# A change to a kernel

A Trainium2 kernel in Tile. Each change is traced through the code before it is run; then its result is given, and at the end why.

## The inputs

From the reference program:

~~~python
D_MODEL = 1024
BATCH = 1
SEQ = 256
DEPTH = 2
CTX_LEN = 256
GRID_W = 64
HEAD_DIM = 64
ROPE_BASE = 10000.0
EPS = 1e-6
CHUNK = 128
D_RET = D_MODEL // 2
D_MLSTM = D_MODEL // 2
H_RET = D_RET // HEAD_DIM
H_MLSTM = D_MLSTM // HEAD_DIM
CONV_W = 3
AB_IN = 4 * D_RET + 4 * D_MLSTM + 4 * H_MLSTM
AB_SPLITS = tuple(int(s) for s in np.cumsum([D_RET] * 4 + [D_MLSTM] * 4))
H_ATTN = D_MODEL // HEAD_DIM
H_KV = 4
GQA_G = H_ATTN // H_KV
WINDOW = 128
BLK = 128
ATTN_IN = D_MODEL + 2 * H_KV * HEAD_DIM
D_FF = ((8 * D_MODEL // 3 + 255) // 256) * 256
N_MIXERS = 2
N_LAYERS_A = (DEPTH + 1) // 2
N_LAYERS_B = DEPTH // 2
N_MOD = 6
MLA_HEADS = 16
Q_LORA = 512
KV_LORA = 256
QK_NOPE = 64
QK_ROPE = 32
V_HEAD = 64
ROPE_THETA = 10000.0
Q_BLOCK = 128
MASK_VALUE = -1e30
GDN_HEADS = 8
GDN_DK = 128
GDN_DV = 128
CONV_K = 4
CHUNK_2 = 64
D_FF_2 = 2816
N_EXPERTS = 8
TOP_K = 2
D_FF_EXPERT = 1408
MLA_IN = Q_LORA + KV_LORA + QK_ROPE
_drawn_inputs = setup_inputs
def setup_inputs(seed=0):
    out = dict(first_inputs(seed))
    for name, value in second_inputs(seed + 1).items():
        if name != "x":
            out[name + "_2"] = value
    return out
def setup_inputs(seed=0):
    import zlib
    import numpy as np
    out = dict(_drawn_inputs(seed))
    spreads = {}
    factors = {'norm_w': 3.653,
     'ret_norm_w': 6.27,
     'mlstm_conv_b': 8.0,
     'mlstm_norm_w': 8.0,
     'attn_q_norm_w': 8.0,
     'attn_k_norm_w': 8.0,
     'attn_sink': 8.0,
     'norm_mix_2': 2.932,
     'mla_q_norm_2': 7.936,
     'mla_kv_norm_2': 3.218,
     'gdn_out_norm_2': 10.787,
     'norm_ffn_2': 8.0}
    for name, (base, spread) in spreads.items():
        noise = np.random.default_rng([zlib.crc32(name.encode()), seed]).standard_normal(out[name].shape)
        drawn = base * np.exp(spread * noise) if base else spread * noise
        out[name] = __import__('jax').numpy.asarray(drawn.astype(out[name].dtype))
    for name, factor in factors.items():
        out[name] = (out[name] * factor).astype(out[name].dtype)
    return out
~~~

## The kernel

This version passes the check below. Parts that the changes do not touch are left out, as marked.

~~~python
import itertools
import math
from contextlib import ExitStack
import numpy as np
import concourse.bass as bass
import concourse.tile as tile
from concourse import mybir
F32 = mybir.dt.float32
FR = mybir.dt.float32r
I32 = mybir.dt.int32
U32 = mybir.dt.uint32
AF = mybir.ActivationFunctionType
# ... lines 13 to 15 left out
P = 128
D = 1024
KD = 8
SEQ = 256
EPS = 1e-6
RSQRT_MAGIC = 1597463007.0
RAW_BUFS = 8
LOOK = 3
WBUFS = 4
# ... lines 25 to 30 stand in the diff
PI32 = 3.1415925
def _cols(a):
    return np.asarray(a).reshape(-1, P).T
def _rep(a):
    a = np.asarray(a).reshape(1, -1)
    return np.broadcast_to(a, (P, a.shape[1]))
def _wblock(w, k0, kn, c0, cn):
    b = w[k0 * P:(k0 + kn) * P, c0:c0 + cn]
    return b.reshape(kn, P, cn).transpose(1, 0, 2).reshape(P, kn * cn)
def _gu(w, k0, kn, g0, u0, n):
    g = w[k0 * P:(k0 + kn) * P, g0:g0 + n].reshape(kn, P, n)
    u = w[k0 * P:(k0 + kn) * P, u0:u0 + n].reshape(kn, P, n)
# ... lines 43 to 48 stand in the diff
    while n < dff:
        s = min(256, dff - n)
        if s == 256:
            t += [_gu(w, 0, 4, n, dff + n, 256), _gu(w, 4, 4, n, dff + n, 256)]
        else:
# ... lines 54 to 60 left out
def _pack_ab_in(w):
# ... lines 62 to 64 left out
    g = np.zeros((D, P), w.dtype)
    for q, ty in enumerate((0, 2, 1, 3)):
        g[:, 32 * q:32 * q + 8] = w[:, 4096 + 8 * ty:4096 + 8 * ty + 8]
    return (feat(0) + feat(512) + feat(1536) + feat(3584) + tok(1024) + [_wblock(g, 0, 8, 0, P)]
            + feat(2048) + feat(2560) + tok(3072))
def host_packs(i):
# ... lines 71 to 78 stand in the diff
    w = f["ffn_w_in"][0]
    p["ffn0_in"] = [_gu(w, 0, 8, P * j, 2816 + P * j, P) for j in range(22)]
    w = f["ffn_w_out"][0]
    p["ffn0_out"] = [_wblock(w, 11 * fh + k0, kn, 512 * n, 512)
                     for fh in range(2) for n in range(2) for k0, kn in FF0_SPLITS]
    w = f["attn_w_in"][0]
    p["attn_in"] = [_wblock(w, 4 * kh, 4, 512 * n, 512) for n in (2, 0, 1) for kh in range(2)]
    w = f["attn_w_out"][0].reshape(2, 2, 4, 64, D).transpose(0, 2, 1, 3, 4).reshape(D, D)
# ... lines 87 to 92 left out
    w = f["mla_w_kvb_2"][0].reshape(256, 16, 2, 64).transpose(0, 2, 1, 3).reshape(256, 2048)
# ... lines 94 to 108 left out
def _ada_b(i):
    return np.concatenate([np.asarray(i["ada_b"]), np.asarray(i["ada_b_2"])], axis=0)
def host_vecs(i):
    f = {k: np.asarray(v) for k, v in i.items()}
    gb = np.zeros((P, 1), np.float32)
# ... lines 114 to 120 stand in the diff
        "gate_b": gb,
        "conv_w": _cols(f["mlstm_conv_w"]), "conv_b": _cols(f["mlstm_conv_b"]),
        "mix_w": np.concatenate([_cols(f["ret_norm_w"]), _cols(f["mlstm_norm_w"])], axis=1),
        "qn": _rep(f["attn_q_norm_w"]), "kn": _rep(f["attn_k_norm_w"]), "sink": _rep(f["attn_sink"]),
        "mla_qn": _cols(f["mla_q_norm_2"]), "mla_kvn": _cols(f["mla_kv_norm_2"]),
        "gconv_w": _cols(f["gdn_conv_w_2"]), "gdn_on": _cols(f["gdn_out_norm_2"]),
        "a_log": _rep(f["gdn_a_log_2"]), "dt_bias": _rep(f["gdn_dt_bias_2"]),
        "ada_b": _cols(_ada_b(i)),
        "router": f["moe_w_router_2"][0].reshape(8, P, 8).transpose(1, 0, 2).reshape(P, 64),
    }
def weight_order(where, part):
    n = lambda pack: range(len(where[pack]))
    down = lambda pack: [(pack, i, where[pack][i][1] // D) for i in n(pack)]
    up = lambda pack, k=4: [(pack, i, k) for i in n(pack)]
    if part == "m0":
        first = [("ab_in", i, 8, k0) for k0 in (0, 4) for i in AB_ORDER[:FIRST]]
# ... lines 137 to 152 left out
def both(*pieces):
    return [(pc, h) for pc in pieces for h in range(2)]
PARTS = ("m0", "f0", "m1", "f1", "m2", "f2", "m3", "f3")
AB_ORDER = (*range(4), 8, 9, *range(4, 8), *range(10, 17))
def host_consts():
    f = np.float32
    r = np.arange(P)
    sel = np.zeros((P, 2), f)
# ... lines 161 to 163 left out
    rows = np.repeat(np.arange(4, dtype=f), 64)
    colp = np.tile(np.arange(64, dtype=f), 4)
    inv = (f(10000.0) ** (-np.arange(16, dtype=f) / f(16))).astype(f)
    ang = np.concatenate([rows[:, None] * inv, colp[:, None] * inv], axis=1).astype(f)
    cos, sin = np.cos(ang).astype(f), np.sin(ang).astype(f)
    rot = np.zeros((P, P), f)
# ... lines 170 to 175 left out
    for m in (2, 4, 8, 16, 32, 64, 128):
        same = (r[:, None] // m) == (r[None, :] // m)
        masks.append((same & ((r[:, None] // (m // 2)) % 2 == 1) & ((r[None, :] // (m // 2)) % 2 == 0)).astype(f))
    ident = np.eye(P, dtype=f)
    lower = np.where(r[None, :] <= r[:, None], f(0), neg)
    return {
        "cc": {"ident": ident, "sel": sel},
        "c0": {"d": (np.arange(384)[None, :] - P - r[:, None]).astype(f),
               "cosT": np.tile(cos.T, (4, 1)), "sinT": np.tile(sin.T, (4, 1)), "rot": rot},
        "c1": {"cos_tok": cos.reshape(2, P, 32).transpose(1, 0, 2).reshape(P, 64),
               "sin_tok": sin.reshape(2, P, 32).transpose(1, 0, 2).reshape(P, 64),
               "win_mask": np.concatenate([lower, np.where(r[None, :] >= r[:, None], f(0), neg)], axis=1)},
        "c2": {"inv_freq": _rep(inv), "causal": lower},
        "c3": {"tri_incl": (r[:, None] <= r[None, :]).astype(f), "ones": np.ones((P, P), f),
               "lvl1T": masks[0].T},
        "c5": {"lvl": np.concatenate(masks[1:], axis=1)},
        "c4": {"tri_strict": (r[:, None] < r[None, :]).astype(f), "iota": _rep(r.astype(f)),
               "sel8": (r[:, None] % 32 == np.arange(8)[None, :]).astype(f)},
    }
def _offsets(arrs):
    o, n = [], 0
    for a in arrs:
        o.append((n, a.shape[1]))
        n += a.shape[1] * P
    return o, n
def host_arrays(inputs):
    packs = host_packs(inputs)
    arrays, where = {}, {}
    for name, tiles in packs.items():
        where[name], _ = _offsets(tiles)
        arrays["w_" + name] = np.concatenate([np.ascontiguousarray(t).reshape(-1) for t in tiles])
    cols = {}
    for group, d in (("vecs", host_vecs(inputs)), *host_consts().items()):
        at = 0
        for k, a in d.items():
            cols[k] = (group, at, a.shape[1])
# ... lines 212 to 218 stand in the diff
    arrays["fnorm"] = np.ascontiguousarray(_rep(inputs["final_norm_2"]))
    return arrays, where
class Route:
    E = 8
    def __init__(self, k, job, A, B):
# ... lines 224 to 228 left out
        router = k.col("router", 0, 8 * E).rearrange("p (k e) -> p k e", e=E)
        self.ar = k.t(k.const, [P, 8, 32], "cs0")
        nc.gpsimd.memset(self.ar, 0.0)
        nc.vector.tensor_tensor(out=self.ar[:, :, 0:E], in0=router, in1=A[:, :, 0:1].to_broadcast([P, 8, E]), op=ALU.mult)
        pb, self.br = k.ps()[:, :E], k.t(pool, [P, E], "br")
        for c in range(8):
            nc.tensor.matmul(pb, B[:, c, 0:1].to_broadcast([P, P]), router[:, c], start=c == 0, stop=c == 7)
        nc.scalar.copy(self.br, pb)
        self.logits = [None, None]
    def turn(self, b, sT):
# ... lines 239 to 242 left out
        pt = [k.ps().rearrange("p (c t) -> p c t", c=4) for _ in range(2)]
        for c in range(8):
            nc.tensor.transpose(pt[c // 4][:, c % 4], job.s[b][:, P * c:P * c + P], k.ident)
        other = nc.vector.tensor_copy if b else nc.scalar.copy
        other(sT[:, 4:8], pt[1])
        self.turned = nc.scalar.copy(sT[:, 0:4], pt[0])
        self.sT = sT
    def score(self, b):
        k, nc, sT = self.k, self.k.nc, self.sT
        other = nc.vector.tensor_copy if b else nc.scalar.copy
        pa, acc = k.ps()[:, :P], k.w512(P)
        for c in range(8):
            g = c % 4
            nc.tensor.matmul(pa[32 * g:32 * g + 32, :], self.ar[:, c], sT[:, c], start=c < 4, stop=c >= 4)
        done = other(acc, pa)
# ... lines 258 to 260 left out
        nc.tensor.matmul(self.logits[b], acc, k.col("sel8", 0, self.E), start=True, stop=True)
    def choose(self, b):
        k, E = self.k, self.E
        vec = k.nc.vector
        T = lambda n, w=E, bufs=1: k.t(self.pool, [P, w], n, bufs=bufs)
        lg, eq, ix = (T(n) for n in ("lg", "eq", "ix"))
        one1, one2 = (T(n, bufs=2) for n in ("one1", "one2"))
        m1, m2, i1, w1, w2 = (k.tiny(1) for _ in range(5))
        io = k.col("iota", 0, E)
# ... lines 270 to 289 left out
    def place(self, b):
        k, sel, pe = self.k, self.sel, self.k.nc.tensor
        pc = k.ps()[:, :self.E]
# ... lines 293 to 336 left out
class Norm:
# ... lines 338 to 343 left out
        self.hi, self.lo, self.f, self.room = [None] * n, [None] * n, {}, None
# ... lines 345 to 352 left out
    def step(self, b, i):
        k, nc, x = self.k, self.k.nc, self.xs[b]
        if i <= self.SQ1:
# ... lines 356 to 358 left out
            self.squared = nc.scalar.activation(k.w512(), x[:, 512 * h:512 * h + 512], AF.Square,
                                                accum_out=self.ss[b][:, h:h + 1])
# ... lines 361 to 381 left out
class Kern:
# ... lines 383 to 387 left out
        self.const = pool("const")
        self.wp = pool("wp")
        self.small = pool("small")
        self.gate = pool("gate")
# ... lines 392 to 406 left out
    def t(self, pool, shape, tag, dt=F32, bufs=1):
        return pool.tile(shape, dt, tag=tag, name=self.uid(tag), bufs=bufs)
    def w512(self, n=512, dt=F32):
        pool, bufs = self.tmp
        return self.t(pool, [P, 512], "w512", dt, bufs)[:, :n]
    def w1k(self, pool, bufs=2):
# ... lines 413 to 415 left out
    def ps(self):
        return self.t(self.psp, [P, 512], "ps", bufs=8)
# ... lines 418 to 422 left out
    def col(self, name, i=0, n=1):
        g, at, _ = self.where["cols"][name]
        return self.grp[g][:, at + i:at + i + n]
    def raw(self, pack, i, c0, c1):
        o, w = self.where[pack][i]
        if self.loan and self.at + len(self.ready) >= self.loan[0]:
            t = self.loan.pop()()
            if len(self.loan) == 1:
                self.loan = []
        else:
            t = self.t(self.wp, [P, 1024], "raw", bufs=RAW_BUFS)
        t = t[:, :c1 - c0]
        self.nc.sync.dma_start(t, self.d["w_" + pack][o:o + P * w].rearrange("(p w) -> p w", p=P)[:, c0:c1])
        return t
    def split(self, src, hi, lo):
        self.first = self.nc.scalar.copy(hi, src)
        self.nc.vector.tensor_tensor(out=lo, in0=src, in1=hi.bitcast(F32), op=ALU.subtract)
    def wk(self, pack, i, k, lo=0, hi=None):
        n = self.where[pack][i][1] // k
        step = max(1, 1024 // n)
        for k0 in range(lo, hi or k, step):
# ... lines 444 to 449 left out
    def ahead(self, n):
        while len(self.ready) < n and self.at + len(self.ready) < len(self.order):
# ... lines 452 to 457 left out
            hi = self.t(pool, [P, 1024], "whi", FR, bufs=bufs)[:, :w]
            lo = self.t(pool, [P, 1024], "wlo", FR, bufs=bufs)[:, :w]
# ... lines 460 to 528 left out
    def rms(self, x, dim, junk):
        ss = self.tiny(1)
        self.nc.scalar.activation(junk, x, AF.Square, accum_out=ss)
        self.nc.gpsimd.tensor_scalar(ss, ss, 1.0 / dim, EPS, ALU.mult, ALU.add)
        return self.rsqrt(ss, 1)
    def head_r(self, xs, H, dim, mult, eps):
        n = len(xs)
        v = self.tiny(n * H)
        for i, x in enumerate(xs):
            sq = self.w512(H * dim).rearrange("p (h e) -> p h e", h=H)
# ... lines 539 to 552 left out
            self.nc.scalar.activation(self.tiny(1), self.one, func)
    def setup(self):
        nc = self.nc
        for name in ("vecs", "cc"):
            self.group(name, self.const, nc.sync)
# ... lines 558 to 634 stand in the diff
                nc.scalar.copy(m[pc, v][:, 512 * h:512 * h + 512], pg)
            return
        pt = self.ps()[:, 0:8].rearrange("p (j v) -> p j v", v=2)
        for j in range(4):
# ... lines 639 to 647 stand in the diff
        return Norm(self, x, [b // 2 for b in range(blocks)], A, B)
    def parts(self):
        if not self.hl:
            self.hl = [self.t(self.hp, [P, 2, 8, P], n, FR) for n in ("hi", "lo")]
        return self.hl
    def norm_h(self, job):
        job.tiles = self.parts()
        for z, t in zip((job.hi, job.lo), job.tiles):
# ... lines 656 to 659 left out
    def xT(self, s, g, A, B, v, hi=None, lo=None):
        nc = self.nc
        pt = self.ps()
        for j in range(4):
            c = 4 * g + j
            nc.tensor.transpose(pt[:, P * j:P * j + P], s[:, P * c:P * c + P], self.ident)
        f = self.w512().rearrange("p (j t) -> p j t", j=4)
        for j in range(4):
            c = 4 * g + j
            a, bb = A[:, c, v:v + 1], B[:, c, v:v + 1]
            if j % 2:
                nc.scalar.activation(f[:, j], pt[:, P * j:P * j + P], AF.Identity, bias=bb, scale=a)
                if hi is not None:
                    self.split(f[:, j - 1:j + 1], hi[:, c - 1:c + 1], lo[:, c - 1:c + 1])
# ... lines 674 to 676 left out
    def resid(self, x, gate, h, psum, eng=None):
        s = slice(512 * h, 512 * h + 512)
        t = self.w512()
        self.nc.vector.tensor_tensor(out=t, in0=psum, in1=gate[:, s], op=ALU.mult)
        return (eng or self.nc.vector).tensor_tensor(out=x[:, s], in0=x[:, s], in1=t, op=ALU.add)
    def down_mm(self, a, KC, k, w, acc, b, hs=(0, 1)):
# ... lines 683 to 685 left out
    def lead(self, a, pack, begun, pool=None):
        if pool:
            self.tail = pool, pack, (8 - TAIL) * D
        ws = (w for i in range(len(self.where[pack])) for w in self.wk(pack, i, 2))
        begun += [[], ws, [[self.ps() for _ in range(2)]]]
        for k in range(8 - TAIL):
            look, self.look = self.look, LOOK if pool else 0
            begun[0].append(next(ws))
# ... lines 694 to 696 left out
    def down(self, a, KC, pack, gate, job, early, pool, first=None, begun=None):
        self.tail = pool, pack, (KC - TAIL) * D
        if KC == 8:
            lead, ws, acc = begun
        else:
            acc = [[self.ps() for _ in range(2)]]
            kn = [w // D for _, w in self.where[pack]]
            ws = (w for i, n in enumerate(kn) for w in self.wk(pack, i, n))
        acc.append([self.ps() for _ in range(2)])
# ... lines 706 to 739 left out
    def ffn(self, mods, pack, job, nxt):
        nc = self.nc
        with ExitStack() as es:
# ... lines 743 to 753 left out
            late = None
            self.table(AF.Silu, job.squared)
            for j in range(11):
# ... lines 757 to 763 left out
                late = lambda j=j, a=a: turn(j, a)
# ... lines 765 to 772 left out
        acc = [self.ps()[:, :n] for _ in blks]
# ... lines 774 to 839 left out
    def mixer0(self, mods):
# ... lines 841 to 843 left out
        with ExitStack() as es:
# ... lines 845 to 847 left out
            with ExitStack() as es2:
                hp = self.pool(es2, "l0h")
                hi = self.t(hp, [P, 8, 512], "h_hi", FR)
                lo = self.t(hp, [P, 8, 512], "h_lo", FR)
                xq = [self.t(keep, [P, 2, D], z) for z in ("q", "k")]
                xn = [xq[b // 2][:, b % 2] for b in range(4)]
                junk = mix[0].rearrange("p (u b) h e -> p u (b h e)", u=2)
# ... lines 855 to 871 left out
                def modulate(cs):
                    A, B = mods[1], mods[0]
# ... lines 874 to 893 left out
                with ExitStack() as es3:
                    rows = self.mlstm_rows(*gates, keep, self.pool(es3, "l0g"))
# ... lines 896 to 911 left out
    def feat(self, h, i, acc=None, lo=0, hi=8, side={}):
        acc = acc or [self.ps() for _ in range(2)]
# ... lines 914 to 920 left out
        for b, acc in enumerate(self.proj(h, "ab_in", base, 512, range(4))):
            self.nc.scalar.copy(dst[:, b, :, 0:64], acc.rearrange("p (h e) -> p h e", h=8))
    def retention(self, h, keep, hp, gt, mix, begun):
# ... lines 924 to 927 left out
        for name, base in (("q", 0), ("k", 2)):
            dst = self.t(keep, [P, 4, 512], name)
# ... lines 930 to 945 left out
        def head(hd):
            lgf, lgb = self.col("lg", hd), self.col("lg", 8 + hd)
            T = self.t(hp, [P, 2, 384], "rT", bufs=2)
# ... lines 949 to 966 left out
            for s in range(4):
                nt = 256 if s < 2 else 512
                pS = p01[:, 256 * s:256 * s + 256] if s < 2 else self.ps()
# ... lines 970 to 973 left out
                else:
                    tt = T[:, :, SL[s % 2]]
                    o, pS = (z.rearrange("p (a t) -> p a t", a=2) for z in (o, pS))
# ... lines 977 to 1000 left out
        pg = self.ps()
# ... lines 1002 to 1007 left out
    def mlstm_in(self, h, keep, turn):
        vec, act = self.nc.vector, self.nc.scalar
        qk = []
        for ci, name in enumerate(("q", "k")):
            dst = self.t(keep, [P, 4, 512], name)
# ... lines 1013 to 1073 left out
    def mlstm(self, q_, k_, mv, rows, mix, mp, side, half):
# ... lines 1075 to 1077 left out
        idr = self.t(mp, [64, 64], "idr", FR)
# ... lines 1079 to 1082 left out
        def weights(hd, dr):
            rw = 32 * dr + hd
# ... lines 1085 to 1104 left out
        def weigh(W, pieces, p01, pS):
            blk = {(b, b): P * b for b in range(4)}
# ... lines 1107 to 1116 left out
        def apply(hd, dr, W, blk):
            rw = 32 * dr + hd
# ... lines 1119 to 1127 left out
            dst = mix[:, :, hd]
# ... lines 1129 to 1134 left out
        def scores(hd, W):
# ... lines 1136 to 1138 left out
            pS = [p01[:, 0:256], p01[:, 256:512], self.ps(), self.ps()]
# ... lines 1140 to 1213 left out
    def attn1(self, mods, job):
        nc = self.nc
        vec, act, pe, gp = nc.vector, nc.scalar, nc.tensor, nc.gpsimd
        with ExitStack() as es:
# ... lines 1218 to 1234 left out
            def rope(x, out, name, b, H):
                C, S = tab[name]
                f = lambda z: z.rearrange("p h (a j) -> p h a j", a=2)
                bc = lambda z: z[:, b].unsqueeze(1).to_broadcast([P, H, 2, 32])
# ... lines 1239 to 1242 left out
            with ExitStack() as es2:
                hp = self.pool(es2, "ath")
# ... lines 1245 to 1249 left out
                for z, n in ((job.hi, "hi"), (job.lo, "lo")):
                    z[:] = [t for u in range(2) for t in
                            self.t(hp, [P, 2, 8, P], n, FR, bufs=2).rearrange("p b k t -> b p k t")]
                h = job.hi, job.lo
# ... lines 1254 to 1258 left out
                hp = self.pool(es2, "ath2")
                qT = self.t(pool, [P, 16, 256], "qT", FR)
                kT, kl = (self.t(pool, [P, 4, 512], n, FR) for n in ("kT", "kl"))
                def keys():
# ... lines 1263 to 1265 left out
                    for b in range(4):
                        act.copy(v[:, b], accs[b][:, 256:])
                    k3 = [z[:, :256].rearrange("p (h e) -> p h e", h=4) for z in accs]
                    r = [z for u in range(2) for z in self.head_r(k3[2 * u:2 * u + 2], 4, 64, 1.0 / 64, EPS)]
                    for b in range(4):
                        kn = self.w512(256).rearrange("p (h e) -> p h e", h=4)
                        vec.tensor_tensor(out=kn, in0=k3[b], in1=r[b].unsqueeze(2).to_broadcast([P, 4, 64]), op=ALU.mult)
                        kd.append(self.t(hp, [P, 4, 2, 64], "kd", bufs=4))
                        if b < 2:
                            rope(kn, kd[b][:, :, 0], "kn", b, 4)
                        else:
                            vec.tensor_tensor(out=kd[b][:, :, 0], in0=kn,
                                              in1=self.col("kn", 0, 64).unsqueeze(1).to_broadcast([P, 4, 64]), op=ALU.mult)
                        act.copy(kd[b][:, :, 1], kd[b][:, :, 0])
                    yield
                    for b in range(4):
                        pt = self.ps().rearrange("p (h t) -> p h t", h=4)
                        for kv in range(4):
                            pe.transpose(pt[:, kv], kd[b][:, kv].rearrange("p u e -> p (u e)"), self.ident)
                        self.split(pt, kT[:, :, P * b:P * b + P], kl[:, :, P * b:P * b + P])
                def queries(n):
# ... lines 1287 to 1290 left out
                    qs = [self.t(hp, [P, 8, 2, 64], "qn", FR, bufs=2) for _ in range(2)]
                    for b in range(2):
                        q = self.w512().rearrange("p (h e) -> p h e", h=8)
                        rope(q3[b], q, "qn", b, 8)
                        self.split(q, *(qs[b][:, :, i] for i in range(2)))
                    rq[n] = self.head_r(q3, 8, 64, 1.0 / 64, EPS)
                    yield
                    for b in range(2):
                        for g in range(2):
                            pt = self.ps().rearrange("p (c t) -> p c t", c=4)
                            for c in range(4):
                                pe.transpose(pt[:, c], qs[b][:, 4 * g + c].rearrange("p i e -> p (i e)").bitcast(F32),
                                             self.ident)
                            act.copy(qT[:, 8 * n + 4 * g:8 * n + 4 * g + 4, P * b:P * b + P], pt)
                self.pipe([keys(), queries(0), queries(1)], fill=1, newest=True)
            self.hp = self.pool(self.es, "hp", right=False)
# ... lines 1307 to 1314 stand in the diff
            def unit(b, pr, e, g2, PT, po):
                off = P * (1 - b)
                kv = 2 * pr + e
                mx, den, m2 = self.tiny(2), self.tiny(2), self.tiny(2)
                pS, px = [], []
                for i in range(2):
                    q = qT[:, 4 * kv + 2 * g2 + i, P * b:P * b + P]
# ... lines 1322 to 1328 stand in the diff
                vec.scalar_tensor_tensor(out=mx, in0=mx, scalar=-1.0, in1=r, op0=ALU.mult, op1=ALU.mult)
                snk = slice(4 * kv + 2 * g2, 4 * kv + 2 * g2 + 2)
                vec.tensor_tensor(out=mx, in0=mx, in1=nsink[:, snk], op=ALU.min)
                vec.tensor_tensor(out=m2, in0=mx, in1=nsink[:, snk], op=ALU.subtract)
                for i in range(2):
                    p = self.t(pool, [P, 512], "pexp", bufs=7)
                    act.activation(p, pS[i], AF.Exp, bias=mx[:, i:i + 1], scale=r[:, i:i + 1], accum_out=den[:, i:i + 1])
                    px.append(p)
# ... lines 1337 to 1343 left out
                for i in range(2):
                    pt = self.ps().rearrange("p (c t) -> p c t", c=4)
                    for c in range(4):
                        pe.transpose(pt[:, c], px[i][:, P * c:P * c + P], self.ident)
                    act.copy(PT[:, :, 2 * g2 + i], pt)
# ... lines 1349 to 1351 left out
                if e == 0:
                    po.append(self.ps())
# ... lines 1354 to 1356 left out
                if e:
                    c4 = slice(4 * pr, 4 * pr + 4)
                    self.split(po[0].rearrange("p (g t) -> p g t", g=4), oh[:, b, c4], ol[:, b, c4])
# ... lines 1360 to 1377 left out
            self.tmp = self.small, 4
            return job
    def mla(self, mods, job):
        nc = self.nc
        vec, act, pe, gp = nc.vector, nc.scalar, nc.tensor, nc.gpsimd
        H = 16
        scale = 96 ** -0.5
        with ExitStack() as es:
# ... lines 1386 to 1412 left out
            def rope(x, b, n, out):
                f = lambda z: z.rearrange("p h (a j) -> p h a j", a=2)
                bc = lambda z: z[:, b].unsqueeze(1).to_broadcast([P, n, 2, 16])
# ... lines 1416 to 1424 left out
            hp = self.pool(es3, "mlah")
            job.room = lambda b: self.t(hp, [P, H, 96], "cat0").rearrange("p h e -> p (h e)")[:, :D]
            h = job.hi, job.lo
            def latent(i0, dim, n, w, out):
# ... lines 1429 to 1441 left out
                for b in range(2):
                    pt = self.ps()
                    for c in range(kc):
                        pe.transpose(pt[:, P * c:P * c + P], ss[b][:, P * c:P * c + P], self.ident)
                    o = self.w512(dim).rearrange("p (c t) -> p c t", c=kc)
                    for c in range(kc):
                        if c % 2:
                            act.mul(o[:, c], pt[:, P * c:P * c + P], self.col(w, c))
                        else:
                            vec.tensor_scalar(o[:, c], pt[:, P * c:P * c + P], self.col(w, c), None, ALU.mult)
                    self.split(o, *(z[:, :, P * b:P * b + P] for z in out))
            kr = self.t(hp, [P, 2, 32], "kr")
            kvl, ql = ([self.t(hp, [P, kc, 256], f"l{kc}{i}", FR) for i in range(2)] for kc in (2, 4))
            cat = [self.t(hp, [P, H, 96], f"cat{b}") for b in range(2)]
            def cat_T(b, dst):
                for g in range(4):
                    pt = self.ps().rearrange("p (h t) -> p h t", h=4)
                    for i in range(4):
                        pe.transpose(pt[0:96, i], cat[b][:, 4 * g + i], self.ident)
                    act.copy(dst[:, 4 * g:4 * g + 4, P * b:P * b + P], pt[0:96])
                    yield
            self.pipe([latent(0, 256, 288, "mla_kvn", kvl), latent(2, 512, 512, "mla_qn", ql)], fill=1, newest=True)
            def kv_up(n):
                w = list(self.wk("mla_kvb", n, 2))
                for b in range(2):
                    for hf in range(2):
# ... lines 1468 to 1471 left out
                        if n == 0:
                            act.copy(cat[b][:, 8 * hf:8 * hf + 8, 0:64], acc.rearrange("p (h e) -> p h e", h=8))
                        else:
                            done = act.copy(v[:, b, 512 * hf:512 * hf + 512], acc)
                if n:
                    self.table(AF.Exp, done)
                if n == 0:
                    for b in range(2):
                        rk = self.t(hp, [P, 32], "rk", bufs=2)
                        rope(kr[:, b:b + 1], b, 1, rk.unsqueeze(1))
                        gp.tensor_copy(cat[b][:, :, 64:96], rk.unsqueeze(1).to_broadcast([P, H, 32]))
# ... lines 1483 to 1488 left out
            cat = [self.t(hp, [P, H, 96], f"cat{b}") for b in range(2)]
            for n in range(3):
                w = list(self.wk("mla_qb", n, 4))
                for b in range(2):
                    acc = self.ps()
                    for k in range(4):
                        self.mm3(acc, [z[:, k, P * b:P * b + P] for z in ql], w[k], k == 0, k == 3)
                    act.copy(cat[b].rearrange("p h e -> p (h e)")[:, 512 * n:512 * n + 512], acc)
            for b in range(2):
                rope(cat[b][:, :, 64:96], b, H, cat[b][:, :, 64:96])
            self.fill()
# ... lines 1500 to 1507 stand in the diff
                [room(2, f"l4{i}") for i in range(2)], [room(3, "cat0"), room(1, "l20")]))
            def unit(b, c):
                nk = P * (b + 1)
                pS = self.ps()[:, :2 * nk].rearrange("p (i k) -> p i k", i=2)
                mx, den = self.tiny(2), self.tiny(2)
# ... lines 1513 to 1519 stand in the diff
                for i in range(2):
                    act.activation(p[:, i], pS[:, i], AF.Exp, bias=mx[:, i:i + 1], scale=scale,
                                   accum_out=den[:, i:i + 1])
                vec.reciprocal(den, den)
                for i in range(2):
# ... lines 1525 to 1529 left out
                for i in range(2):
                    for kb in range(b + 1):
                        pe.transpose(pt[:, i, kb], p[:, i, P * kb:P * kb + P], self.ident)
                PT = pT[c % 4][:, :2 * nk].rearrange("p (i c t) -> p i c t", i=2, c=b + 1)
                act.copy(PT, pt)
# ... lines 1535 to 1541 left out
                self.split(po, oh[:, b, c], ol[:, b, c])
# ... lines 1543 to 1553 left out
            self.tmp = self.small, 4
            return job
    def gdn(self, mods, job):
        nc = self.nc
        vec, act, pe, gp = nc.vector, nc.scalar, nc.tensor, nc.gpsimd
        H = 8
        with ExitStack() as es:
            pool = self.pool(es, "gd")
            self.group("c3", pool)
            tri, ones = self.col("tri_incl", 0, P), self.col("ones", 0, P)
            sz = self.t(pool, [P, 2, D], "sz")
# ... lines 1565 to 1573 left out
            bc4 = lambda z: z.unsqueeze(2).to_broadcast([P, 4, P])
            bcm = lambda z: z.unsqueeze(1).to_broadcast([P, 4, P])
# ... lines 1576 to 1587 left out
            def decay(b, h0):
                pg = h4of(self.ps())
# ... lines 1590 to 1604 left out
            def level(lv, b, h0):
                mask = bcm(self.col("lvl", P * lv, P)).bitcast(I32)
# ... lines 1607 to 1643 left out
            with ExitStack() as es2:
                hp = self.pool(es2, "gdh")
# ... lines 1646 to 1648 left out
                ab = self.t(hp, [P, 2, 2, H], "ab")
# ... lines 1650 to 1659 left out
                bc = lambda z: z.unsqueeze(1).to_broadcast([P, 2, H])
# ... lines 1661 to 1668 left out
                pc = self.ps()[:, :32].rearrange("p (a b h) -> p a b h", a=2, b=2)
# ... lines 1670 to 1751 left out
            def second():
                halves = [(h0, slice(h0, h0 + 4)) for h0 in (0, 4)]
# ... lines 1754 to 1809 left out
    def experts(self, rnd, mods, route, pool):
        nc = self.nc
        vec, act, pe, gp = nc.vector, nc.scalar, nc.tensor, nc.gpsimd
        A, B, gate = mods[4], mods[3], mods[5, 0]
# ... lines 1814 to 1818 left out
        late = []
# ... lines 1820 to 1882 left out
        def expert(e):
# ... lines 1884 to 1920 left out
            def scatter():
# ... lines 1922 to 1927 left out
                for b in range(2):
                    for hf in range(2):
                        po = self.ps()
                        parts = [(i, y_) for i in (e - 1, e) for y_ in ys[i, hf]]
                        for n, (i, y_) in enumerate(parts):
                            pe.matmul(po, back[i % 2][0][:, P * b:P * b + P], y_, start=n == 0, stop=n == 3)
                        self.resid(self.x[:, b], gate, hf, po, None if e == 7 else gp)
# ... lines 1935 to 1939 left out
            if e % 2:
                late.append(scatter)
        got, ys = {}, {}
        self.filler.append(gather(0, steps))
        while 0 not in got:
            self.fill()
        for e in range(8):
            if e % 2 == 0 and e < 6:
                self.filler.append(gather(e // 2 + 1))
# ... lines 1949 to 1954 left out
    def final(self, y, fn):
# ... lines 1956 to 1964 left out
        def done(b, last):
# ... lines 1966 to 1970 left out
            for h, eng in enumerate((self.nc.sync, self.nc.scalar)):
# ... lines 1972 to 1974 left out
    def main(self, out):
        self.out = out
        self.setup()
        self.stream([o for p in PARTS for o in weight_order(self.where, p)])
        m, job = {}, None
        self.mod(0, [(pc, h) for h in range(2) for pc in (1, 0)], m, True)
        for l, mixer in enumerate((self.mixer0, self.attn1, self.mla, self.gdn)):
            job = mixer(m, job) if l else mixer(m)
# ... lines 1983 to 1992 stand in the diff
    from concourse.bass_utils import run_bass_kernel_spmd
    arrays, where = host_arrays(inputs)
    nc = bacc.Bacc("TRN2", target_bir_lowering=False, num_devices=1)
    dram = {n: nc.dram_tensor(f"in_{n}_dram", a.shape, mybir.dt.from_np(a.dtype), kind="ExternalInput").ap()
            for n, a in arrays.items()}
    out = nc.dram_tensor("out_0_dram", (SEQ, D), F32, kind="ExternalOutput").ap()
# ... lines 1999 to 2002 left out
    r = run_bass_kernel_spmd(nc, [{f"in_{n}_dram": a for n, a in arrays.items()}], core_ids=[0])
    return r.results[0]["out_0_dram"].reshape(1, SEQ, D)
~~~

## The check

Each version is built for the chip and then run in the instruction-level simulator with its race detector on. The run must end, and the outputs must be finite and agree with the reference within bounds. A version can fail by a data race, a semaphore race, a deadlock, NaN or inf, wrong values, a read of memory that it has not written, or a refusal by the build. The simulator fills memory that was never written with NaN and refuses most reads of bytes that still belong to an earlier tile. Tile gives a tile its slot at its first write; tiles of one tag take their slots in the order in which the code first writes them, while other ready work may be reordered; a deadlock over slots is found when the kernel is built. The race detector takes semaphore waits and drains, with what follows from them, as order. Queue order serves between TensorE's matmuls and transposes, except in the row-tile case below; on another engine it does not order a compute instruction's write after an earlier compute instruction's read, whatever the distance. It also counts as data races, when nothing orders them, two engines on one PSUM bank and 32-partition quadrant, reads included; two matmuls from different row tiles of one tiling mode into one bank and quadrant; and two Pool instructions in which different Q7 cores both read or both write the same 16 partitions, the cores being counted from each operand's start partition. A wait on an engine's compute instruction covers its earlier compute instructions. Most reads of SBUF or PSUM bytes last written under another tensor's name are refused, padding included.

## Change 1, to the kernel above

~~~diff
--- before.py
+++ after.py
@@ -25,6 +25,7 @@
 TAIL = 4
 FIRST = 3
 MW = 5
+ADA = 4
 MF = (0, 2, 4, 6, 8, 9)
 ROUND_MAGIC = 12582912.0
 TWO_PI = (6.28125, 0.0019350051879882812, 3.019916050561733e-07)
@@ -43,6 +44,8 @@
     return np.concatenate([g, u], axis=2).transpose(1, 0, 2).reshape(P, kn * 2 * n)
 def _pack_ada(w):
     return [_wblock(w, 4 * kh, 4, 512 * n, 512) for n in range(12) for kh in range(2)]
+def _pack_ada_T(w):
+    return list(w.T.reshape(-1, P, D))
 def _pack_ffn_in(w, dff):
     t = []
     n = 0
@@ -71,8 +74,8 @@
     f = {k: np.asarray(v) for k, v in i.items()}
     p = {}
     for l in range(2):
-        p[f"ada{l}"] = _pack_ada(f["ada_w"][l])
-        p[f"ada{l + 2}"] = _pack_ada(f["ada_w_2"][l])
+        p[f"ada{l}"] = (_pack_ada_T if l else _pack_ada)(f["ada_w"][l])
+        p[f"ada{l + 2}"] = _pack_ada_T(f["ada_w_2"][l])
     p["ab_in"] = _pack_ab_in(f["ab_w_in"][0])
     w = f["ab_w_out"][0]
     p["ab_out"] = [_wblock(w, 4 * kh, 4, 512 * n, 512) for n in range(2) for kh in range(2)]
@@ -114,7 +117,7 @@
     for q, ty in enumerate((0, 2, 1, 3)):
         gb[32 * q:32 * q + 8, 0] = f["mlstm_gate_b"][0][ty]
     return {
-        "c": _cols(f["c"]), "c_ctx": _cols(f["c_ctx"]), "c_2": _cols(f["c_2"]),
+        "c": _cols(f["c"]), "c_ctx": _cols(f["c_ctx"]),
         "nw": np.concatenate([_cols(f["norm_w"]), *[
             _cols(np.stack([f["norm_mix_2"][l], f["norm_ffn_2"][l]])) for l in range(2)]], axis=1),
         "lg": _rep(f["ret_log_gamma"]),
@@ -212,7 +215,8 @@
             at += a.shape[1]
         arrays[group] = np.ascontiguousarray(np.concatenate(list(d.values()), axis=1, dtype=np.float32))
     where["cols"] = cols
-    arrays["gate_b"] = np.ascontiguousarray(_ada_b(inputs).reshape(4, 6, 2, 512)[:, [2, 5]].reshape(16, 512))
+    arrays["gate_b"] = np.ascontiguousarray(np.asarray(inputs["ada_b"])[0].reshape(6, 2, 512)[[2, 5]].reshape(4, 512))
+    arrays["c_row"] = np.concatenate([np.asarray(inputs[n]).reshape(1, D) for n in ("c", "c_2")])
     arrays["x"] = np.ascontiguousarray(np.asarray(inputs["x"])[0])
     arrays["ctx"] = np.ascontiguousarray(np.asarray(inputs["ctx"])[0])
     arrays["pos"] = np.ascontiguousarray(np.asarray(inputs["positions_2"]).reshape(2, P).T)
@@ -558,77 +562,115 @@
         self.ident = self.col("ident", 0, P)
         self.selr = self.t(self.const, [P, 2], "selr", FR)
         nc.vector.tensor_copy(self.selr, self.col("sel", 0, 2))
+        self.idr = self.t(self.const, [P, P], "idr", FR)
+        nc.vector.tensor_copy(self.idr, self.ident)
         self.mhalf = self.t(self.const, [P, 8], "mhalf")
         nc.gpsimd.memset(self.mhalf, -0.5)
         self.one, self.minus, self.e = (self.t(self.const, [P, 1], n) for n in ("one", "minus", "e"))
         for z, val in ((self.one, 1.0), (self.minus, -1.0), (self.e, math.e)):
             nc.gpsimd.memset(z, val)
-        self.cs = []
-        for blk, names in enumerate((("c", "c_ctx"), ("c_2",))):
-            cs = self.t(self.const, [P, 8, 32], f"cs{blk}")
-            nc.gpsimd.memset(cs, 0.0)
-            for v, name in enumerate(names):
-                nc.scalar.activation(cs[:, :, v], self.col(name, 0, 8), AF.Silu)
-            self.cs.append(cs)
+        self.cs = self.t(self.const, [P, 8, 32], "cs0")
+        nc.gpsimd.memset(self.cs, 0.0)
+        for v, name in enumerate(("c", "c_ctx")):
+            nc.scalar.activation(self.cs[:, :, v], self.col(name, 0, 8), AF.Silu)
     def load_x(self, name, pool, tag):
         t = self.t(pool, [P, 2, D], tag)
         for b in range(2):
             self.nc.gpsimd.dma_start(t[:, b], self.d[name][b * P:(b + 1) * P])
         return t
-    def mod(self, *a):
-        g = self.ada(*a)
+    def mod(self, l, pieces, m, *a):
+        g = (self.ada if l else self.ada0)(l, pieces, m, *a)
         self.adas.append(g)
         self.filler.append(g)
-    def ada(self, l, halves, m, eager=False):
+    def ada0(self, l, halves, m, eager=False):
         nc = self.nc
-        cs = self.cs[l // 2]
-        nv = 2 if l == 0 else 1
         late = None
         for pc, h in halves:
             gate = pc in (2, 5)
             if h == 0:
                 if gate:
-                    for v in range(nv):
+                    for v in range(2):
                         m[pc, v] = self.t(self.gate, [P, D], "g", bufs=4)
                 else:
                     m[pc] = self.t(self.small, [P, 8, 2], f"mod{pc}", bufs=2)
-            if True:
-                n = 2 * pc + h
-                if gate:
-                    ab = self.t(self.small, [2, 512], "ab")
-                    r = 4 * l + 2 * (pc // 5) + h
-                    nc.sync.dma_start(ab, self.d["gate_b"][r:r + 1].to_broadcast([2, 512]))
-                rw = [self.raw(f"ada{l}", 2 * n + k // 4, 512 * (k % 4), 512 * (k % 4) + 1024)
-                      .rearrange("p (k n) -> p k n", k=2) for k in range(0, 8, 2)]
+            n = 2 * pc + h
+            if gate:
+                ab = self.t(self.small, [2, 512], "ab")
+                r = 2 * (pc // 5) + h
+                nc.sync.dma_start(ab, self.d["gate_b"][r:r + 1].to_broadcast([2, 512]))
+            rw = [self.raw("ada0", 2 * n + k // 4, 512 * (k % 4), 512 * (k % 4) + 1024)
+                  .rearrange("p (k n) -> p k n", k=2) for k in range(0, 8, 2)]
+            yield True
+            pa = self.ps()
+            for k in range(8):
+                g = k % 4
+                self.moded = nc.tensor.matmul(pa[32 * g:32 * g + 32, :], self.cs[:, k, :], rw[k // 2][:, k % 2, :],
+                                              start=k < 4, stop=k >= 4)
+            if late:
+                late()
+            two = self.t(self.small, [P, 2, 512], "acc", FR)
+            if gate:
+                t = self.w512()
+                nc.scalar.copy(t, pa)
+                nc.vector.tensor_tensor(out=t[0:2], in0=t[0:2], in1=ab, op=ALU.add)
+                acc = two[:, 0], two[:, 1]
+                self.split(t, *acc)
+            else:
+                acc = two[:, 0].bitcast(F32)
+                nc.scalar.copy(acc, pa)
+            late = lambda acc=acc, h=h, pc=pc: self.ada_out(pc, h, acc, m)
+            if eager and h == 0:
+                late()
+                late = None
+            yield
+        yield
+        late()
+    def ada(self, l, pieces, m):
+        nc = self.nc
+        c = self.t(self.small, [P, 2, 512], "acc").rearrange("p a n -> p (a n)")
+        nc.scalar.dma_start(c, self.d["c_row"][l // 2:l // 2 + 1].to_broadcast([P, D]))
+        nc.scalar.activation(c, c, AF.Silu)
+        for pc in pieces:
+            gate = pc in (2, 5)
+            out = self.t(self.small, [P, 8, 2], f"mod{pc}", bufs=2)
+            for k0 in range(0, 8, ADA):
+                raw = [self.raw(f"ada{l}", 8 * pc + k, 0, D) for k in range(k0, k0 + ADA)]
                 yield True
-                pa = self.ps()
-                for k in range(8):
-                    g = k % 4
-                    self.moded = nc.tensor.matmul(pa[32 * g:32 * g + 32, :], cs[:, k, :], rw[k // 2][:, k % 2, :],
-                                     start=k < 4, stop=k >= 4)
-                if late:
-                    late()
-                if gate:
-                    t = self.w512()
-                    nc.scalar.copy(t, pa)
-                    nc.vector.tensor_tensor(out=t[0:2], in0=t[0:2], in1=ab, op=ALU.add)
-                    acc = [self.t(self.small, [P, 512], z, FR) for z in ("acc", "acl")]
-                    self.split(t, *acc)
-                else:
-                    acc = self.t(self.small, [P, 512], "acc")
-                    nc.scalar.copy(acc, pa)
-                late = lambda acc=acc, h=h, pc=pc: self.ada_out(l, pc, h, nv, acc, m)
-                if eager and h == 0:
-                    late()
-                    late = None
-                yield
-        if late:
+                for k, w in enumerate(raw, k0):
+                    nc.vector.scalar_tensor_tensor(out=w, in0=w, scalar=1.0, in1=c, op0=ALU.mult, op1=ALU.mult,
+                                                   accum_out=out[:, k, 0:1])
+                if k0 + ADA < 8:
+                    yield
+            col = out[:, :, 0:1]
+            bias = lambda n, i: self.col(n, i, 8).unsqueeze(2)
+            nc.gpsimd.tensor_tensor(out=col, in0=col, in1=bias("ada_b", 48 * l + 8 * pc), op=ALU.add)
+            if pc in (1, 4):
+                nc.gpsimd.tensor_scalar(col, col, 1.0, None, ALU.add)
+                nc.gpsimd.tensor_tensor(out=col, in0=col, in1=bias("nw", 8 * (2 * l + pc // 4)), op=ALU.mult)
+            if gate:
+                m[pc, 0] = self.rows(col)
+            else:
+                m[pc] = out
             yield
-            late()
-    def ada_out(self, l, pc, h, nv, acc, m):
+    def rows(self, col):
+        nc = self.nc
+        hi, lo = (self.t(self.small, [P, 8], z, FR) for z in ("ghi", "glo"))
+        col = col.rearrange("p k o -> p (k o)")
+        self.split(col, hi, lo)
+        g = self.t(self.gate, [P, D], "g", bufs=4)
+        for h in range(2):
+            pg = self.ps()
+            for j in range(4):
+                k = 4 * h + j
+                for z in (hi, lo):
+                    nc.tensor.matmul(pg[:, P * j:P * j + P], z[:, k:k + 1].to_broadcast([P, P]), self.idr,
+                                     start=j == 0 and z is hi, stop=j == 3 and z is lo)
+            nc.scalar.copy(g[:, 512 * h:512 * h + 512], pg)
+        return g
+    def ada_out(self, pc, h, acc, m):
         nc = self.nc
         if pc in (2, 5):
-            for v in range(nv):
+            for v in range(2):
                 pg = self.ps()
                 for i in range(2):
                     nc.tensor.matmul(pg, self.selr[:, v:v + 1].to_broadcast([P, P]), acc[i], start=i == 0, stop=i == 1)
@@ -639,9 +681,9 @@
             nc.tensor.matmul(pt[:, j, :], acc[:, P * j:P * j + P], self.col("sel", 0, 2), start=True, stop=True)
         dst = m[pc][:, 4 * h:4 * h + 4, :]
         bc = lambda name, i: self.col(name, i, 4).unsqueeze(2).to_broadcast([P, 4, 2])
-        nc.vector.tensor_tensor(out=dst, in0=pt, in1=bc("ada_b", 48 * l + 8 * pc + 4 * h), op=ALU.add)
+        nc.vector.tensor_tensor(out=dst, in0=pt, in1=bc("ada_b", 8 * pc + 4 * h), op=ALU.add)
         if pc in (1, 4):
-            nc.vector.scalar_tensor_tensor(out=dst, in0=dst, scalar=1.0, in1=bc("nw", 8 * (2 * l + pc // 4) + 4 * h),
+            nc.vector.scalar_tensor_tensor(out=dst, in0=dst, scalar=1.0, in1=bc("nw", 8 * (pc // 4) + 4 * h),
                                            op0=ALU.add, op1=ALU.mult)
     def norm(self, blocks, A, B):
         x = [self.x[:, 0], self.x[:, 1]] + ([self.cx[:, 0], self.cx[:, 1]] if blocks == 4 else [])
@@ -1307,8 +1349,7 @@
             es2 = ExitStack()
             pool = self.pool(es2, "ato")
             oh, ol = self.parts()
-            idr, mask = self.t(pool, [P, P], "idr", FR), self.t(pool, [P, 256], "mask", FR)
-            act.copy(idr, self.ident)
+            mask = self.t(pool, [P, 256], "mask", FR)
             act.copy(mask, self.col("win_mask", 0, 256))
             nsink = self.t(pool, [P, 16], "nsink")
             gp.tensor_scalar(nsink, self.col("sink", 0, 16), -1.0, None, ALU.mult)
@@ -1322,7 +1363,7 @@
                     z = self.ps()
                     pe.matmul(z, q, kT[:, kv], start=True, stop=False)
                     pe.matmul(z, q[0:64], kl[0:64, kv], start=False, stop=False)
-                    pe.matmul(z[:, off:off + P], idr, mask[:, P * b:P * b + P], start=False, stop=True)
+                    pe.matmul(z[:, off:off + P], self.idr, mask[:, P * b:P * b + P], start=False, stop=True)
                     vec.tensor_reduce(out=mx[:, i:i + 1], in_=z, axis=AX.X, op=ALU.max)
                     pS.append(z)
                 r = rq[pr][b][:, 4 * e + 2 * g2:4 * e + 2 * g2 + 2]
@@ -1500,8 +1541,7 @@
             for _ in cat_T(0, qT):
                 pass
             oh, ol = self.parts()
-            idr, mask = (self.t(hp, [P, P], n, FR) for n in ("idr", "mask"))
-            act.copy(idr, self.ident)
+            mask = self.t(hp, [P, P], "mask", FR)
             act.copy(mask, self.col("causal", 0, P))
             room = lambda n, tag: self.t(hp, [P, n, 512], tag)
             pexp, pT = ([t[:, i] for t in z for i in range(t.shape[1])] for z in (
@@ -1513,7 +1553,7 @@
                 for i in range(2):
                     hd = 2 * c + i
                     pe.matmul(pS[:, i], qT[:, hd, P * b:P * b + P], kT[:, hd, :nk], start=i == 0, stop=False)
-                    pe.matmul(pS[:, i, P * b:P * b + P], idr, mask, start=False, stop=i == 1)
+                    pe.matmul(pS[:, i, P * b:P * b + P], self.idr, mask, start=False, stop=i == 1)
                 vec.tensor_reduce(out=mx, in_=pS, axis=AX.X, op=ALU.max)
                 vec.tensor_scalar(mx, mx, -scale, None, ALU.mult)
                 p = pexp[c % 4][:, :2 * nk].rearrange("p (i k) -> p i k", i=2)
@@ -1983,10 +2023,10 @@
             self.fill_all()
             if l < 3:
                 nxt = {}
-                self.mod(l + 1, both(1, 0), nxt)
+                self.mod(l + 1, (1, 0), nxt)
                 job = self.ffn(m, f"ffn{l}", job, nxt) if l else self.ffn0(m, job, nxt)
                 m = nxt
-                self.mod(l + 1, both(2, 4, 3, 5), m)
+                self.mod(l + 1, (2, 4, 3, 5), m)
         self.moe(m, job)
 def kernel(**inputs):
     import concourse.bacc as bacc
~~~

### Trace

1. Hunks in order.
 - `ADA = 4` and `_pack_ada_T`: a new constant and a transposed pack.
 - `host_packs`: ada1, ada2 and ada3 become lists of [128, 1024] tiles; ada0 keeps its old form.
 - `host_vecs`: column `c_2` is dropped.
 - `host_arrays`: `gate_b` shrinks to 4 rows; `c_row` [2, 1024] is new.
 - `setup`: `self.idr` (FR, const) is new, and `self.cs` becomes one tile.
 - `mod` dispatches to `ada0` for l = 0 and to a new `ada` for the rest.
 - `ada0`: tag `acc` becomes [P, 2, 512] FR, and tag `acl` goes.
 - `ada`: row products on the Vector engine, results in tag `mod{pc}`, gates through `rows`.
 - `ada_out` is specialised to layer 0.
 - `attn1` and `mla` use `self.idr` in place of local copies.
 - `main` passes piece tuples to `mod`.

2. Do the transposed packs match their indices? `w.T.reshape(-1, P, D)` on a [1024, 6144] weight gives 48 tiles. Tile 8·pc + k holds output features 1024·pc + 128·k + p, on partition p. `self.raw(f"ada{l}", 8 * pc + k, 0, D)` reads a [128, 1024] slice. The first trip is pc = 1, k = 0, tile 8; a middle one is pc = 2, k = 4, tile 20; the last is pc = 5, k = 7, tile 47. All lie in range, and feature 128·k + p in `out[:, k, 0]` matches the layout of `_cols`.

3. The Vector product: `scalar_tensor_tensor(out=w, in0=w, scalar=1.0, in1=c, ..., accum_out=out[:, k, 0:1])`. `w` and `c` are both [128, 1024] F32 in SBUF starting at partition 0, so the quadrants agree. `c` is DMAed from `c_row` row l // 2: row 0 for l = 1, row 1 for l = 2 and 3. It is then passed through Silu in place, a read and write at the same addresses. The sum over 1024 inputs is the wanted dot product, and the overwritten `w` has no other reader.

4. Can the raw ring stall? One trip holds `ADA` = 4 raw tiles out of `RAW_BUFS` = 8, and the former code also held four. They are released by the Vector products after the yield. Nothing printed makes these products wait on a later raw tile.

5. Tag `acc` has one slot, and `c` lives for a whole `ada` generator. Could the next `c` wait for ever? `self.mod(l + 1, (1, 0), nxt)` follows `self.fill_all()`, so layer l's generators have run out by then. The (2, 4, 3, 5) generator is appended after the ffn that uses nxt[1] and nxt[0]. In `ada0`, the preceding `late()` is issued ahead of the new `two`, so its reads come before the slot is taken again. No cycle shows in the printed lines.

6. Gates in `rows`: `z[:, k:k + 1].to_broadcast([P, P])` is the stationary operand and `self.idr` the moving one, both FR. out[m, n] = Σ_p z[p]·I[p, n] = z[n], which puts feature 128·k + n in every row. `start` is true only for j = 0 with hi. It clears the bank's bits over all four quadrants, as the Trainium skill's PSUM page states, so hi at j = 1 to 3 overwrites and lo adds. Eight matmuls fill one bank, and `nc.scalar.copy` evacuates it. The `split` sources are [P, 8] and written. Sound.

7. Pool operands: `col`, `ada_b` and `nw` are all in SBUF, with eight columns each. `ada_b` at 48·l + 8·pc stays within 192 columns, the last start being 184. `nw` at 8·(2l + pc // 4) ends at 64. For l = 1, index 2l + pc // 4 is 2 for pc = 1 and 3 for pc = 4, matching the former formula. Legal.

8. Now the columns of `out`, allocated as `self.t(self.small, [P, 8, 2], f"mod{pc}", bufs=2)`. Writers: `accum_out=out[:, k, 0:1]`, then the Pool operations on `col = out[:, :, 0:1]`. Column 1 has no writer, yet `m[pc] = out` hands the whole tile on. Does any consumer for l ≥ 1 read column 1?

9. Formerly `cs = self.cs[l // 2]` gave l = 1 the block with both `c` and `c_ctx`. `ada_out` wrote `dst = m[pc][:, 4 * h:4 * h + 4, :]` with both columns through the two-column `sel`. `nv` restricted only the gates. So layer 1's column 1 held the c_ctx modulation, and now nothing computes it: `c_row` holds only `c` and `c_2`.

10. The consumer: `norm` builds `x = [self.x[:, 0], self.x[:, 1]] + ([self.cx[:, 0], self.cx[:, 1]] if blocks == 4 else [])` with v list `[b // 2 for b in range(blocks)]`, which is 0, 0, 1, 1 for four blocks. `xT` takes `A[:, c, v:v + 1], B[:, c, v:v + 1]`. A four-block job therefore reads column 1 for the context.

11. Is layer 1's job a four-block one? `attn1` fills `z[:] = [t for u in range(2) for t in ...]`, with two tiles of two blocks each, for both `job.hi` and `job.lo`: four entries. `keys` loops `for b in range(4)`, and `kT` is [P, 4, 512], which is 256 own tokens plus 256 context tokens. Blocks 2 and 3 skip the rotary step, as context does. The printed constructor of such a job is `norm`. The line in `ffn0` that calls it and the body of `Norm` are left out, so the call itself is not visible. Nothing printed offers another v for the context blocks.

12. What do those bytes hold? `mod1` and `mod0` have two slots. Layer 0's tiles take one each, fully written by `ada0`. Layer 1's pieces are the second of their tags and take the other slot, where only even words are written. Block 2, c = 0 then reads `A[:, 0, 1:2]` as a pointer scale, which this tile never wrote. It is either initial NaN or bytes of another tile. For l = 2 and 3, `mla` loops over two blocks and `Route` reads `A[:, :, 0:1]`, so only layer 1 is hit.

13. The remaining hunks: `self.idr` is written in `setup` before `attn1` or `mla` uses it, and local `mask` is still written by `act.copy`. `cs0` in `Route` reuses the slot of `self.cs`, whose readers belong to layer 0. `self.moded` is now set only in `ada0`; its readers are left out.

14. Weighing: packs, gates and slots hold up. The context modulation of layer 1 has lost its producer while the printed v list still selects it. Schedule does not matter, because no instruction writes those words. The expected first failure is a read of unwritten modulation columns in layer 1's context norm; NaN downstream would be the next symptom. The residual doubt is the unseen body of `Norm`.

Verdict before the run: it reads memory that it has not written, or goes out of bounds (chance of passing: 12 in 100).

### Result

The version read memory that it had not written, or went out of bounds.

~~~text
RuntimeError: Attempt to read data for sbuf tensor mod1_685_3559 (id: 485) accessed memory that's uninitialized
~~~

## Trying a fix

Steps 8 to 12 already found this fault. `mod1` in the message is the tag of piece 1, the scale A; 685 is the kernel's own `uid` count, and 3559 and id 485 are the tool's own numbering. The unwritten words are likely column 1 of layer 1's tile, selected for context blocks. The repair must supply the `c_ctx` modulation for pieces 1 and 0, in slots that exist already.

~~~diff
--- before.py
+++ after.py
@@ -75,5 +75,6 @@
     p = {}
     for l in range(2):
-        p[f"ada{l}"] = (_pack_ada_T if l else _pack_ada)(f["ada_w"][l])
+        w = f["ada_w"][l]
+        p[f"ada{l}"] = _pack_ada(w)[:8] + _pack_ada_T(w)[8:] if l else _pack_ada(w)
         p[f"ada{l + 2}"] = _pack_ada_T(f["ada_w_2"][l])
     p["ab_in"] = _pack_ab_in(f["ab_w_in"][0])
@@ -580,5 +581,8 @@
         return t
     def mod(self, l, pieces, m, *a):
-        g = (self.ada if l else self.ada0)(l, pieces, m, *a)
+        make = self.ada if l else self.ada0
+        if l == 1 and 1 in pieces:
+            make, pieces = self.ada0, both(*pieces)
+        g = make(l, pieces, m, *a)
         self.adas.append(g)
         self.filler.append(g)
@@ -599,5 +603,5 @@
                 r = 2 * (pc // 5) + h
                 nc.sync.dma_start(ab, self.d["gate_b"][r:r + 1].to_broadcast([2, 512]))
-            rw = [self.raw("ada0", 2 * n + k // 4, 512 * (k % 4), 512 * (k % 4) + 1024)
+            rw = [self.raw(f"ada{l}", 2 * n + k // 4, 512 * (k % 4), 512 * (k % 4) + 1024)
                   .rearrange("p (k n) -> p k n", k=2) for k in range(0, 8, 2)]
             yield True
@@ -619,5 +623,5 @@
                 acc = two[:, 0].bitcast(F32)
                 nc.scalar.copy(acc, pa)
-            late = lambda acc=acc, h=h, pc=pc: self.ada_out(pc, h, acc, m)
+            late = lambda acc=acc, h=h, pc=pc: self.ada_out(l, pc, h, acc, m)
             if eager and h == 0:
                 late()
@@ -668,5 +672,5 @@
             nc.scalar.copy(g[:, 512 * h:512 * h + 512], pg)
         return g
-    def ada_out(self, pc, h, acc, m):
+    def ada_out(self, l, pc, h, acc, m):
         nc = self.nc
         if pc in (2, 5):
@@ -682,7 +686,7 @@
         dst = m[pc][:, 4 * h:4 * h + 4, :]
         bc = lambda name, i: self.col(name, i, 4).unsqueeze(2).to_broadcast([P, 4, 2])
-        nc.vector.tensor_tensor(out=dst, in0=pt, in1=bc("ada_b", 8 * pc + 4 * h), op=ALU.add)
+        nc.vector.tensor_tensor(out=dst, in0=pt, in1=bc("ada_b", 48 * l + 8 * pc + 4 * h), op=ALU.add)
         if pc in (1, 4):
-            nc.vector.scalar_tensor_tensor(out=dst, in0=dst, scalar=1.0, in1=bc("nw", 8 * (pc // 4) + 4 * h),
+            nc.vector.scalar_tensor_tensor(out=dst, in0=dst, scalar=1.0, in1=bc("nw", 8 * (2 * l + pc // 4) + 4 * h),
                                            op0=ALU.add, op1=ALU.mult)
     def norm(self, blocks, A, B):
~~~

Layer 1's pieces 1 and 0 go through `ada0`, whose two-column `self.cs` fills both columns. Tiles 0 to 7 of `ada1` hold their matmul form, and tiles 16 to 47 keep the transposed form for the other pieces. No on-chip tile is added, and a trip still holds four raw tiles. The risks are a later fault that the first one hid and the left-out filler order at the hand-over of the single `acc` slot; both seem moderate. Chance of passing: 77 in 100.

The patched version passed the check.

The pass bears out that giving layer 1's pieces 1 and 0 both columns removes the refused read (simulator only, not run on a chip). The patch cures the fault. It gives up the Vector product path for those two pieces, and tiles 8 to 15 of `ada1` are packed and no longer read. That the reader was the context norm, and the filler order round the single `acc` slot, rest on left-out lines.

## Why change 1 failed

The rule, that memory must be written before it is read, comes from the check. Before the change, `ada_out` protected layer 1: it wrote `dst = m[pc][:, 4 * h:4 * h + 4, :]`, both columns, from the block with `c` and `c_ctx`; `nv` limited only the gates.

A chip would be harmed too: the context would be modulated by whatever bytes lay there (not run).

The trace in hindsight. Steps 8 to 12 decided it, and they hold. Recounted: 48 tiles; `ada_b` last start 48·3 + 40 = 184 of 192; `nw` end 8·7 + 8 = 64; v list 0, 0, 1, 1.

Step 11 rested on a left-out call to `norm`, and steps 11 and 14 on the unseen body of `Norm`. The message settles that unwritten words of a `mod1` tile are read, and the pass of the patched version, which fills both columns for layer 1 alone, fits that account. Step 12 left open initial NaN or another tile's bytes; the message says uninitialized. The slot stalls asked about in steps 4 and 5 did not occur: a deadlock over slots is found when the kernel is built, and the failing version was built and ran up to the refused read.

To carry over. When a producer is rewritten to fill only some columns of a tile that keeps its shape, list every index at which the remaining consumers read it, per layer, and check that each still has a writer.
